# A change to a kernel

A Trainium2 kernel in raw Bass. Each change is traced through the code before it is run; then its result is given, and at the end why.

## The inputs

From the reference program:

~~~python
D_MODEL = 2048
BATCH = 1
SEQ = 256
DEPTH = 1
CHUNK = 64
D_MIX = D_MODEL
HEAD_DIM = 128
LRU_HEADS = 6
D_LRU = LRU_HEADS * HEAD_DIM
CONV_A = 4
LRU_C = 8.0
CONV_GROUPS = 4
D_CONV = CONV_GROUPS * HEAD_DIM
CONV_B = 3
SB_HEADS = 6
D_SB = SB_HEADS * HEAD_DIM
Q_BLOCK = 128
IN_SPLIT_SIZES = (D_LRU, D_LRU, D_CONV, D_CONV, D_CONV, D_SB, D_SB, D_SB)
D_IN = 2 * D_LRU + 3 * D_CONV + 3 * D_SB
N_GROUPS = 4
EXPERTS_PER_GROUP = 8
N_EXPERTS = N_GROUPS * EXPERTS_PER_GROUP
TOP_K = 2
D_EXPERT = 512
ROW_BLOCK = 128
EPS = 1e-6
kernel_name = 'hymba_style_rglru_shortconv_stickbreak_hiermoe'
_drawn_inputs = setup_inputs
def setup_inputs(seed: int = 0) -> dict:
    key = jax.random.key(seed)
    ks = jax.random.split(key, 24)
    f32 = jnp.float32
    nrm = lambda k, shape, sc: jax.random.normal(k, shape, f32) * sc
    u = jax.random.uniform(ks[9], (DEPTH, D_LRU), f32, minval=0.9, maxval=0.999)
    sig = u ** (1.0 / LRU_C)
    lam = jnp.log(sig) - jnp.log1p(-sig)
    return {
        'x': jax.random.normal(ks[0], (BATCH, SEQ, D_MODEL), f32),
        'norm_mix': 1.0 + nrm(ks[1], (DEPTH, D_MODEL), 0.1),
        'w_in': nrm(ks[2], (DEPTH, D_MODEL, D_IN), D_MODEL ** -0.5),
        'conv_a_w': nrm(ks[3], (DEPTH, CONV_A, D_LRU), CONV_A ** -0.5),
        'conv_a_b': nrm(ks[4], (DEPTH, D_LRU), 0.02),
        'lru_wa': nrm(ks[5], (DEPTH, LRU_HEADS, HEAD_DIM, HEAD_DIM), HEAD_DIM ** -0.5),
        'lru_ba': nrm(ks[6], (DEPTH, D_LRU), 0.02),
        'lru_wx': nrm(ks[7], (DEPTH, LRU_HEADS, HEAD_DIM, HEAD_DIM), HEAD_DIM ** -0.5),
        'lru_bx': nrm(ks[8], (DEPTH, D_LRU), 0.02),
        'lru_lam': lam,
        'conv_b_w': nrm(ks[10], (DEPTH, CONV_B, D_CONV), CONV_B ** -0.5),
        'q_norm': 1.0 + nrm(ks[11], (DEPTH, HEAD_DIM), 0.1),
        'k_norm': 1.0 + nrm(ks[12], (DEPTH, HEAD_DIM), 0.1),
        'mix_norm': 1.0 + nrm(ks[13], (DEPTH, D_MIX), 0.1),
        'w_out': nrm(ks[14], (DEPTH, D_MIX, D_MODEL), D_MIX ** -0.5),
        'norm_ffn': 1.0 + nrm(ks[15], (DEPTH, D_MODEL), 0.1),
        'w_router_group': nrm(ks[16], (DEPTH, D_MODEL, N_GROUPS), D_MODEL ** -0.5),
        'b_router_group': nrm(ks[17], (DEPTH, N_GROUPS), 0.01),
        'w_router_expert': nrm(ks[18], (DEPTH, D_MODEL, N_EXPERTS), D_MODEL ** -0.5),
        'b_router_expert': nrm(ks[19], (DEPTH, N_EXPERTS), 0.01),
        'w_gate': nrm(ks[20], (DEPTH, N_EXPERTS, D_MODEL, D_EXPERT), D_MODEL ** -0.5),
        'w_up': nrm(ks[21], (DEPTH, N_EXPERTS, D_MODEL, D_EXPERT), D_MODEL ** -0.5),
        'w_down': nrm(ks[22], (DEPTH, N_EXPERTS, D_EXPERT, D_MODEL), D_EXPERT ** -0.5),
    }
def setup_inputs(seed=0):
    import zlib
    import numpy as np
    out = dict(_drawn_inputs(seed))
    spreads = {}
    factors = {'lru_ba': 8.0, 'lru_bx': 8.0, 'b_router_group': 8.0, 'b_router_expert': 4.225}
    for name, (base, spread) in spreads.items():
        noise = np.random.default_rng([zlib.crc32(name.encode()), seed]).standard_normal(out[name].shape)
        drawn = base * np.exp(spread * noise) if base else spread * noise
        out[name] = __import__('jax').numpy.asarray(drawn.astype(out[name].dtype))
    for name, factor in factors.items():
        out[name] = (out[name] * factor).astype(out[name].dtype)
    return out
~~~

## The kernel

This version passes the check below. Parts that the changes do not touch are left out, as marked.

~~~python
from contextlib import ExitStack
import numpy as np
import concourse.bass as bass
from concourse import mybir
F32 = mybir.dt.float32
F32R = mybir.dt.float32r
BF16 = mybir.dt.bfloat16
I32 = mybir.dt.int32
ALU = mybir.AluOpType
ACT = mybir.ActivationFunctionType
AX = mybir.AxisListType.X
P = 128
EPS = 1e-6
MASKED = -1e30
LRU_C = 8.0
def hymba_layer(nc, x, norm_mix, w_in, conv_a_w, conv_a_b, lru_wa, lru_ba, lru_wx, lru_bx, lru_lam,
                conv_b_w, q_norm, k_norm, mix_norm, w_out, norm_ffn, w_router_group, b_router_group,
                w_router_expert, b_router_expert, w_gate, w_up, w_down, out):
    _, SEQ, D = x.shape
    TILES = SEQ // P
    KC = D // P
# ... lines 22 to 25 left out
    NG = w_router_group.shape[2]
    NE = w_router_expert.shape[2]
# ... lines 28 to 31 left out
    PW = 256
    PIECE = KC * PW * 4
    MIX_RING, MOE_RING = 4, 8
# ... lines 35 to 42 left out
    N_IN = len(order)
    N_OUT = D // PW
# ... lines 45 to 50 stand in the diff
    QUADS = NE // QI
    XQ = 4
    NX = XQ * QI
    NI = NE + NX + QI
    H = KC // 2
    DB = D // 4
# ... lines 57 to 63 left out
    with ExitStack() as ctx:
        def sem(name):
            return ctx.enter_context(nc.semaphore(name))
        base = 16512
        def at(name, shape, dt, offset):
            return nc.alloc_sbuf_tensor_at(name, [P] + shape, dt, offset=base + offset)
# ... lines 70 to 76 left out
        x_acc = at("x_acc", [TILES, D], F32, o)
# ... lines 78 to 112 left out
        scores0 = at("scores0", [2, 2, TILES * P + P], F32, o)
        scores1 = at("scores1", [2, 2, TILES * P + P], F32, o + 6 * SEQ * 4)
# ... lines 115 to 132 stand in the diff
        fold = at("fold", [SLOTS], F32, o + 512)
        iota_s = at("iota_s", [SLOTS], F32, o + 640)
        prm_rows = at("prm_rows", [P], F32, o + 768)
        prm = at("prm", [96], F32, o + 1280)
        gain_ffn = at("gain_ffn", [KC], F32, o + 1664)
        b_rt = at("b_rt", [NG + NE], F32, o + 1728)
# ... lines 139 to 144 left out
        ssq = at("ssq", [TILES, 12], F32, o + 2432)
        sel_b = at("sel_b", [TILES, NE], BF16, o + 2528)
        squares = at("squares", [TILES, PW], F32, o + 2688)
# ... lines 148 to 158 left out
        R_Q, R_K = R_MIX + KC, R_MIX + KC + 1
        R_FFN = R_K + 1
        R_ALL = R_FFN + KC
        prm_sources = [(R_CA, conv_a_w[0].rearrange("j (h p) -> (j h) p", p=P)),
# ... lines 163 to 168 left out
                       (R_Q, q_norm), (R_K, k_norm), (R_FFN, norm_ffn[0].rearrange("(h p) -> h p", p=P))]
        PARS = 16 * len(prm_sources)
        ROUTER_PARS = 16 * 5
        banks = ctx.enter_context(nc.psum_tensor("banks", [P, 8, 512], F32))
        bank = [banks[:, i, :] for i in range(8)]
        AUX = 4
# ... lines 175 to 180 stand in the diff
        piece_in = [sem(f"piece_in{i}") for i in range(MOE_RING)]
        starter_in, lodger_in = sem("starter_in"), sem("lodger_in")
# ... lines 183 to 185 left out
        cross_out, proj_free = sem("cross_out"), sem("proj_free")
        aux_full, aux_free = sem("aux_full"), sem("aux_free")
        act_step, dve_step, pool_step = sem("act_step"), sem("dve_step"), sem("pool_step")
        ssq_ready, var_ready, std_ready = sem("ssq_ready"), sem("var_ready"), sem("std_ready")
# ... lines 190 to 208 left out
        y_sq_last = sem("y_sq_last")
        y_hi_ready = sem("y_hi_ready")
# ... lines 211 to 220 stand in the diff
        silu_ready, hid_ready = sem("silu_ready"), sem("hid_ready")
        y_out_act, y_out_dve = sem("y_out_act"), sem("y_out_dve")
# ... lines 223 to 226 left out
        MOE_ORDER = [6, 7] + [(N_MIX + i) % MIX_RING for i in range(MIX_RING)] + [4, 5]
        MIX_USES = [len(range(i, N_MIX, MIX_RING)) for i in range(MIX_RING)] + [0] * 4
        PER_QUAD = PARTS * QI
        assert PER_QUAD % MOE_RING == 0
        LODGER, STARTER = PARTS - 1, MOE_RING
        AHEAD = [m for m in range(MOE_RING + 2) if m not in (LODGER, STARTER)] + [STARTER, LODGER]
# ... lines 233 to 288 left out
        def aux(u):
            return bank[AUX + u % 4]
        def main_part(n):
            return banks[:, 2 * (n % 2):2 * (n % 2) + 2, 0:PW]
        def cross_part(n):
            return banks[:, 2 * (n % 2):2 * (n % 2) + 2, PW:2 * PW]
        def proj_place(n):
            if order[n] < BLK_V:
# ... lines 297 to 302 stand in the diff
        block = ctx.enter_context(nc.Block())
        @block.sync
        def _(sp):
            for t in range(TILES):
                sp.dma_start(x_acc[:, t, :], x_t[t]).then_inc(x_in[t], 16)
            sp.dma_start(gain_rows[0:KC, :], norm_mix[0].rearrange("(c p) -> c p", p=P)).then_inc(gain_in, 16)
# ... lines 309 to 312 left out
            def router_parameters():
                sp.dma_start(w_rt[:, :, 0:NG], w_router_group[0].rearrange("(c p) g -> p c g", p=P)).then_inc(router_in, 16)
                sp.dma_start(w_rt[:, :, NG:], w_router_expert[0].rearrange("(c p) g -> p c g", p=P)).then_inc(router_in, 16)
                sp.dma_start(b_rt[:, 0:NG], b_router_group.to_broadcast([P, NG])).then_inc(router_in, 16)
                sp.dma_start(b_rt[:, NG:], b_router_expert.to_broadcast([P, NE])).then_inc(router_in, 16)
                sp.dma_start(gain_ffn[:, :], norm_ffn[0].rearrange("(p c) -> p c", c=KC)).then_inc(router_in, 16)
                sp.wait_ge(hT_full, KC // 2)
                sp.dma_start(lru_w[:, 0], lru_wa[0].rearrange("h i j -> i h j")).then_inc(lru_in, 16)
                sp.dma_start(lru_w[:, 1], lru_wx[0].rearrange("h i j -> i h j")).then_inc(lru_in, 16)
            for n in range(N_MIX):
# ... lines 323 to 339 left out
                if n == N_IN + 1:
                    sp.wait_ge(lru_out, 1)
                    for t in range(TILES):
                        sp.dma_start(x_acc[:, t, :], x_t[t]).then_inc(x_again, 16)
            def quad(q, n_extra=None):
                def first_pieces(order):
                    for m in order:
                        k, i = m // PARTS, m % PARTS
                        if slot_of(m) < 2 and m < MOE_RING:
# ... lines 349 to 362 stand in the diff
                        if m == LODGER:
                            dst, landed_in = lodger, lodger_in
                        elif m == STARTER:
                            dst, landed_in = starter, starter_in
                        else:
                            dst, landed_in = ring[place_of(k, i)], piece_in[place_of(k, i)]
                        sp.dma_start(dst[:, :].rearrange("p (c n) -> p c n", n=src.shape[2]),
                                     src).then_inc(landed_in, 16)
                def item_twins(k, e):
                    for part, whole in enumerate((w_gate_p, w_up_p, w_down_p)):
# ... lines 373 to 376 left out
                        else:
                            sp.wait_ge(piece_used, q * PER_QUAD + 2 * (3 * k + part) - 6)
# ... lines 379 to 383 left out
                                                 piece_in[place], 16)
                        else:
# ... lines 386 to 392 stand in the diff
                        item_twins(k, q * QI + k)
                    else:
# ... lines 395 to 402 left out
            sp.wait_ge(table_ready, 1)
# ... lines 404 to 409 left out
            for b in range(8):
                t, n = b // 4, b % 4
                sp.wait_ge(acc_done, (NE - 1) * 8 + (b + 1))
                sp.dma_start(out_t[t][:, n * DB:(n + 1) * DB], x_acc[:, t, n * DB:(n + 1) * DB]).then_inc(out_done, 16)
            sp.wait_ge(out_done, 16 * 8)
        @block.gpsimd
        def _(pool):
            steps = [0]
            def ordered(ins):
                steps[0] += 1
                ins.then_inc(pool_step, 1)
# ... lines 421 to 428 stand in the diff
            pool.memset(ones_b[:, :], 1.0)
            pool.memset(before[:, :], 1.0)
            pool.iota(iota_s[:, :], [[1, SLOTS]], base=1, channel_multiplier=0,
                      allow_small_or_imprecise_dtypes=True)
            pool.iota(iota_e[:, 0:NE], [[1, NE]], base=0, channel_multiplier=0,
                      allow_small_or_imprecise_dtypes=True)
            pool.iota(iota_e[:, NE:NE + NX + QI], [[1, NX + QI]], base=0, channel_multiplier=0,
                      allow_small_or_imprecise_dtypes=True)
            ordered(pool.iota(desc[:, :], [[-1, 12]], base=12, channel_multiplier=0,
# ... lines 438 to 449 stand in the diff
                    ordered(pool.iota(table_scratch[:, 7:8], [[0, 1]], base=0, channel_multiplier=0,
                                      allow_small_or_imprecise_dtypes=True))
            pool.affine_select(out=before[:, :], in_=before[:, :], compare_op=ALU.is_gt, fill=0.0,
                               base=0, pattern=[[1, P]], channel_multiplier=-1).then_inc(consts_ready, 1)
            for t in range(TILES):
                pool.wait_ge(rstd1_ready, t + 1)
                for k in range(2, 4):
                    d = slice(k * D // 4, (k + 1) * D // 4)
                    pool.tensor_scalar(h_tok[:, t, d], x_acc[:, t, d], ssq[:, t, 2:3], None,
# ... lines 459 to 461 left out
            for j in range(HC):
                pool.wait_ge(proj_free, j + 1)
                b = BLK_Q + 2 * j
                square_blocks(temp[:, 2 * j:2 * j + 2, :], proj[:, b:b + 2, :], qk_sq)
            for b in range(HC // 2):
                z = scores[b][:, 0]
                pool.wait_ge(aux_free, U_Z + 2 * b + 2)
                for part in (z[:, :, 0:P], z[:, :, 2 * P:3 * P]):
                    ins = pool.affine_select(out=part, in_=part, compare_op=ALU.is_gt, fill=MASKED,
                                             base=0, pattern=[[0, 2], [-1, P]], channel_multiplier=1)
# ... lines 472 to 487 left out
            pool.wait_ge(proj_free, S_BG)
# ... lines 489 to 492 left out
            for k in range(N_OUT):
                pool.wait_ge(proj_free, N_IN + k + 1)
# ... lines 495 to 500 left out
        def _(act):
            steps = [0]
            def ordered(ins):
                steps[0] += 1
                ins.then_inc(act_step, 1)
                act.wait_ge(act_step, steps[0])
# ... lines 507 to 514 left out
            for t in range(TILES):
                act.wait_ge(x_in[t], 16)
                act.activation(squares_x[:, t, 0:HEAD_ACT[t]], x_acc[:, t, 0:HEAD_ACT[t]], ACT.Square,
                               accum_out=ssq[:, t, 4:5]).then_inc(ssq_ready, 1)
                act.wait_ge((head_sum, var_ready)[t], 1)
# ... lines 520 to 522 left out
            for k in range(2):
                d = slice(k * D // 4, (k + 1) * D // 4)
                act.activation(h_tok[:, 0, d], x_acc[:, 0, d], ACT.Copy, scale=ssq[:, 0, 2:3]).then_inc(h0_ready, 1)
            act.wait_ge(gain_full, 1)
            act.activation(gain_mix[:, :], bank[6][:, 0:KC], ACT.Copy).then_inc(gain_ready, 1)
# ... lines 528 to 536 left out
            def parameters():
                act.wait_ge(aux_full, U_PRM + 1)
                act.activation(prm[:, 0:R_ALL], aux(U_PRM)[:, 0:R_ALL], ACT.Copy).then_inc(aux_free, 1)
                act.wait_ge(aux_free, U_PRM + 1)
                ordered(act.activation(lru_t[:, 0, :], prm[:, R_LAM:R_LAM + HA], ACT.Abs))
                act.activation(lru_t[:, 1, :], lru_t[:, 0, :], ACT.Exp, scale=-1.0).then_inc(lam_exp, 1)
            def split_high(n, quarters=range(4)):
                if 0 in quarters and n > 0:
                    act.wait_ge(piece_in[n % MIX_RING], 16 * (n // MIX_RING + 1))
                for k in quarters:
                    g = 4 * n + k
                    if n == 0:
# ... lines 549 to 555 stand in the diff
                act.wait_ge(quarter_used, 4 * n + 4)
                act.activation(proj_place(n), cross_part(n), ACT.Copy).then_inc(cross_out, 1)
            def stick_scores(b):
                z = scores[b][:, 0]
                act.wait_ge(aux_full, U_Z + 2 * b + 1)
                act.activation(z[:, :, P:3 * P], aux(U_Z + 2 * b)[:, :].rearrange("p (h k) -> p h k", h=2),
                               ACT.Copy, scale=float(P) ** -0.5).then_inc(aux_free, 1)
                act.wait_ge(aux_full, U_Z + 2 * b + 2)
                act.activation(z[:, :, 0:P], aux(U_Z + 2 * b + 1)[:, 0:2 * P].rearrange("p (h k) -> p h k", h=2),
                               ACT.Copy, scale=float(P) ** -0.5).then_inc(aux_free, 1)
# ... lines 566 to 579 left out
            def weights_transposed(h):
                act.wait_ge(aux_full, U_WT + h + 1)
                act.activation(scores[h // 2][:, 1, h % 2, :], aux(U_WT + h)[:, 0:3 * P], ACT.Copy).then_inc(aux_free, 1)
            def attention_out(b):
                act.wait_ge(aux_full, U_PV + b + 1)
                act.activation(proj[:, BLK_Q + 2 * b:BLK_Q + 2 * b + 2, :],
                               aux(U_PV + b)[:, :].rearrange("p (h k) -> p h k", h=2), ACT.Copy).then_inc(aux_free, 1)
            def lru_gates(heads):
                for h in heads:
# ... lines 589 to 592 left out
                    act.activation(lru_u[:, h, :], aux(u)[:, SEQ:2 * SEQ], ACT.Sigmoid,
                                   bias=prm[:, R_BX + h:R_BX + h + 1]).then_inc(aux_free, 1)
# ... lines 595 to 604 left out
            def y_split_high(k):
                act.wait_ge(quarter_used, 4 * (N_IN - 1) + k + 1)
                for need, a, b in Y_RUNS[Y_ORDER[k]]:
                    act.wait_ge(y_norm, need)
                    moved = 4 * (k - Y_ORDER[k])
                    ins = act.activation(y_hi[:, a + moved:b + moved, :], proj[:, y_block(a):y_block(a) + b - a, :], ACT.Copy)
                ins.then_inc(y_hi_ready, 1)
            def after_residual(k):
# ... lines 613 to 619 stand in the diff
            def transposed_x2(k):
# ... lines 621 to 628 stand in the diff
            rstd_c = proj[:, BLK_K:BLK_K + HC, :]
            for n in range(N_MIX):
                if n == N_IN:
# ... lines 632 to 683 left out
                if n == 17:
                    for b in range(HC // 2):
                        attention_out(b)
                    act.wait_ge(proj_free, S_XB)
# ... lines 688 to 713 left out
            act.wait_ge(var_ready, 2)
            act.activation(ssq[:, :, 2:3], ssq[:, :, 1:2], ACT.Sqrt).then_inc(std_ready, 1)
            load_table(ACT.Exp)
            act.wait_ge(sub_ready, 1)
            act.activation(small[:, 0:TILES * NG], small[:, 0:TILES * NG], ACT.Exp).then_inc(e_ready, 1)
            act.wait_ge(sub_ready, 2)
            act.activation(small[:, TILES * NG:2 * TILES * NG], small[:, TILES * NG:2 * TILES * NG], ACT.Exp).then_inc(e_ready, 1)
            load_table(ACT.Silu)
            def item_step(q, k):
                i = q * QI + k
                begins = first_quad(q) and k == 0
                act.wait_ge(piece_used, i * PARTS + half_order(q).index((0, 1)) + 1)
                if not begins:
                    act.wait_ge(fold_full, i)
                act.activation(gate_sb[:, :].rearrange("p (f k) -> p f k", f=FC),
                               b_gate[:, :].rearrange("p (k f) -> p f k", f=FC), ACT.Copy).then_inc(gate_out, 1)
# ... lines 730 to 737 left out
                act.activation(give[k % 2][:, :, :], b_fold[:, 2 * P:4 * P].rearrange("p (t s) -> p t s", t=TILES),
                               ACT.Copy).then_inc(give_ready, 1)
                act.wait_ge(piece_used, i * PARTS + 6)
                act.activation(y_item[k % 2][0:P // 2, :], b_down[0:P // 2, :], ACT.Copy).then_inc(y_out_act, 1)
# ... lines 742 to 752 left out
            act.wait_ge(table_ready, 1)
# ... lines 754 to 759 left out
        def _(dve):
            steps = [0]
            def ordered(ins):
                steps[0] += 1
                ins.then_inc(dve_step, 1)
                dve.wait_ge(dve_step, steps[0])
            def token_rstd(round_):
                dve.wait_ge(std_ready, round_)
# ... lines 768 to 776 stand in the diff
                r, w = ssq[:, t, 2:3], ssq[:, t, 3:4]
                ordered(dve.scalar_tensor_tensor(squares_x[:, t, HEAD_ACT[t]:], x_acc[:, t, HEAD_ACT[t]:], 1.0,
                                                 x_acc[:, t, HEAD_ACT[t]:], ALU.mult, ALU.mult, accum_out=part[:, 1:2]))
                dve.wait_ge(ssq_ready, t + 1)
                dve.tensor_tensor(total, part[:, 0:1], part[:, 1:2], ALU.add).then_inc((head_sum, var_ready)[t], 1)
                dve.wait_ge((head_sum, var_ready)[t], 1)
                ordered(dve.tensor_scalar(var, total, 1.0 / D, EPS, ALU.mult, ALU.add))
# ... lines 784 to 787 left out
                dve.scalar_tensor_tensor(r, w, 1.5, r, ALU.add, ALU.mult).then_inc(rstd1_ready, 1)
                dve.wait_ge(rstd1_ready, t + 1)
            for k in range(2):
                d = slice(k * D // 4, (k + 1) * D // 4)
                dve.tensor_scalar(h_tok[:, 1, d], x_acc[:, 1, d], ssq[:, 1, 2:3], None, ALU.mult).then_inc(h1_ready, 1)
# ... lines 793 to 802 left out
            def softplus_lam():
# ... lines 804 to 810 left out
                for k in range(8, 0, -1):
                    ordered(dve.scalar_tensor_tensor(lru_c[:, :], lru_c[:, :], 1.0 / (2 * k + 1), s2, ALU.add, ALU.mult))
                ordered(dve.scalar_tensor_tensor(lru_c[:, :], lru_c[:, :], 1.0, s_, ALU.add, ALU.mult))
                ordered(dve.tensor_scalar(s2, prm[:, R_LAM:R_LAM + HA], -1.0, 0.0, ALU.mult, ALU.max))
                ordered(dve.scalar_tensor_tensor(lru_c[:, :], lru_c[:, :], 2.0, s2, ALU.mult, ALU.add))
                ordered(dve.tensor_scalar(lru_c[:, :], lru_c[:, :], 2 * LRU_C, None, ALU.mult))
            def split_low(n, quarters=range(4)):
                for k in quarters:
                    g = 4 * n + k
# ... lines 820 to 826 stand in the diff
                dve.wait_ge(cross_out, n + 1)
                dve.tensor_tensor(proj_place(n), proj_place(n), main_part(n), ALU.add).then_inc(proj_free, 1)
            def normalise_qk(pairs):
                for j in pairs:
                    dve.wait_ge(rstd_ready, j + 1)
                    for b in range(2):
                        blk = BLK_Q + 2 * j + b
                        gain = R_Q if blk < BLK_K else R_K
                        ins = dve.scalar_tensor_tensor(proj[:, blk, :], proj[:, blk, :], prm[:, gain:gain + 1],
                                                       temp[:, 2 * j + b, :], ALU.mult, ALU.mult)
                    ins.then_inc(qk_ready, 1)
            def causal_conv(dst, src, taps, tap_col, bias_col, heads, dst0, src0):
                for h in heads:
                    d, s = dst[:, dst0 + h, :], src[:, src0 + h, :]
                    last = tap_col(taps - 1, h)
# ... lines 842 to 854 left out
            def conv_a_heads(j):
                dve.wait_ge(proj_free, S_XA + j + 1)
# ... lines 857 to 884 left out
            def gated_conv(j):
                dve.wait_ge(proj_free, S_BG + 1 + j)
# ... lines 887 to 889 left out
            def residual(k):
                dve.wait_ge(quarter_used, 4 * (N_IN + k) + 4)
# ... lines 892 to 895 left out
                dve.tensor_tensor(dst, dst, cross_part(N_IN + k), ALU.add).then_inc(proj_free, 1)
            y_, w_ = proj[:, BLK_XA:BLK_XA + HA, :], conv_a[:, :, :]
            for n in range(N_MIX):
# ... lines 899 to 931 left out
                if n == 15:
# ... lines 933 to 935 left out
                    dve.scalar_tensor_tensor(w_, w_, 1.0, y_, ALU.add, ALU.mult).then_inc(expm1_ready, 1)
# ... lines 937 to 946 left out
                if n == 20:
                    gated_conv(0)
                    normalise_y(HC // 2, 0, BLK_K, BLK_Q, HA + HB)
                    split_low(N_IN, range(0, 1))
                    y_split_low(0)
                    normalise_y(HA // 2, HC // 2, BLK_XA, BLK_GA, 0)
                if n == N_IN:
                    normalise_y(1, (HC + HA) // 2, BLK_CG, BLK_BG, HA)
                    split_low(n, range(3, 4))
                    y_split_low(2)
                    normalise_y(1, (HC + HA) // 2 + 1, BLK_CG + 2, BLK_BG + 2, HA + 2)
# ... lines 958 to 971 stand in the diff
                n = int(np.prod(shape))
# ... lines 973 to 982 left out
            lg = take(TT, NG + NE)
# ... lines 984 to 989 left out
            cnt, excl, incl = take(NE), take(NE), take(NE)
            ntab = take(2 + NX + QI)
            lg_g, lg_e = lg[:, :, 0:NG], lg[:, :, NG:].rearrange("p t (g j) -> p t g j", g=NG)
            def over_g(a):
                return a.to_broadcast([P, TT, NG])
            def over_e(a):
                return a.unsqueeze(3).to_broadcast([P, TT, NG, EG])
            desc_g = desc[:, 0:NG].unsqueeze(1).to_broadcast([P, TT, NG])
            desc_e = desc[:, 0:EG].unsqueeze(1).unsqueeze(1).to_broadcast([P, TT, NG, EG])
# ... lines 999 to 1005 stand in the diff
            ordered(dve.tensor_reduce(m1, lg_e, AX, ALU.max))
# ... lines 1007 to 1011 left out
            dve.tensor_reduce(g_mark, t4, AX, ALU.max)
            ordered(dve.tensor_reduce(mark, t8, AX, ALU.max))
# ... lines 1014 to 1022 left out
            ordered(dve.tensor_tensor(t8, one1, one2, ALU.add))
            dve.tensor_tensor(sel_b[:, :, :].rearrange("p t (g j) -> p t g j", g=NG), t8, over_e(g_one),
# ... lines 1025 to 1027 left out
            dve.tensor_reduce(pg, g_exp, AX, ALU.add)
            ordered(dve.tensor_scalar(weight1, e_exp, 1.0, None, ALU.add))
            dve.reciprocal(pg, pg)
# ... lines 1031 to 1037 stand in the diff
                r = rank_item[:, :, bass.ds(q * QI, QI)]
                for t in range(TILES):
# ... lines 1040 to 1043 left out
                for t in range(TILES):
                    ins = dve.tensor_scalar(pick[:, t], chosen[:, t], ssq[:, t, 2:3], None, ALU.mult)
                ins.then_inc(pick_ready, 1)
            def choose_gates(q):
                g = gate_item[:, :, bass.ds(q * QI, QI)]
                for t in range(TILES):
                    ins = dve.tensor_tensor(pick_gate[:, t], chosen[:, t],
# ... lines 1051 to 1056 stand in the diff
            ordered(dve.tensor_tensor(one2, one2, over_e(weight2), ALU.mult))
            ordered(dve.tensor_tensor(one1, one1, one2, ALU.add))
            ordered(dve.tensor_tensor(gate_item[:, :, 0:NE].rearrange("p t (g j) -> p t g j", g=NG), over_e(g_one),
# ... lines 1060 to 1063 left out
            by_item = it.unsqueeze(2).to_broadcast([P, M, NE])
            def by_expert(a):
# ... lines 1066 to 1071 stand in the diff
                ordered(dve.tensor_copy(excl, incl))
                ordered(dve.tensor_tensor_scan(incl, excl, excl, 0.0, ALU.add, ALU.max))
# ... lines 1074 to 1077 left out
            def fill_table():
# ... lines 1079 to 1085 left out
                dve.tensor_copy(tab[:, :], ntab[:, 0:2 + NX]).then_inc(table_ready, 1)
# ... lines 1087 to 1095 left out
            def gather_out(q):
                for b in range(4):
                    dve.wait_ge(gath_full, q * 4 + (b + 1))
                    if not first_quad(q) and b == 0:
                        dve.wait_ge(piece_used, q * PER_QUAD - 2)
# ... lines 1101 to 1104 left out
            def accumulate(i, t):
                for n in range(4):
                    dve.wait_ge(comb_full, i * 8 + (4 * t + n + 1))
                    dst = x_acc[:, t, n * DB:(n + 1) * DB]
                    if isinstance(i, int) and i == 0:
                        if t == 0 and n == 0:
                            dve.wait_ge(x2_perm_ready, N_OUT)
                            dve.wait_ge(piece_used, LODGER + 1)
# ... lines 1113 to 1119 left out
            def item_step(q, k, further_quad=False):
# ... lines 1121 to 1125 left out
                dve.wait_ge(piece_used, i * PARTS + 4)
# ... lines 1127 to 1131 left out
                if not begins:
                    dve.wait_ge(piece_used, i * PARTS)
# ... lines 1134 to 1139 left out
                dve.wait_ge(piece_used, i * PARTS + 6)
                dve.tensor_copy(y_item[k % 2][P // 2:P, :], b_down[P // 2:P, :]).then_inc(y_out_dve, 1)
# ... lines 1142 to 1174 left out
        def _(pe):
            def keep_clock(scratch, n):
                for _ in range(n):
                    pe.matmul(scratch[:, 0:P], ident[:, :], ident[:, :], start=True, stop=True)
# ... lines 1179 to 1181 left out
            pe.transpose(bank[6][:, 0:KC], gain_rows[0:KC, :], ident[0:KC, 0:KC]).then_inc(gain_full, 1)
# ... lines 1183 to 1199 left out
            def piece(n, parity, kind):
                if not (isinstance(n, int) and n < 2):
                    pe.wait_ge(proj_free, n - 1)
                for k in range(4):
# ... lines 1204 to 1207 left out
                    if isinstance(n, int) and n == 0:
                        pe.wait_ge(hT_ready, 2 * k + 2)
                    if isinstance(n, int) and n == N_IN - 1 and k == 1:
                        yb_sums(0)
                    if isinstance(n, int) and n == N_IN:
# ... lines 1213 to 1220 stand in the diff
                            w_c, a_c = w_split[:, k, cc], (y_parts if kind == "y" else hT)[:, c]
                            stationary, moving = (w_c, a_c) if kind == "w" else (a_c, w_c)
                            pe.matmul(dst[:, 0:2 * PW], stationary[:, 0, cols], moving.rearrange("p s n -> p (s n)"),
                                      start=(k == 0 and cc == 0), stop=False)
                            ins = pe.matmul(dst[:, PW:2 * PW], stationary[:, 1, cols], moving[:, 0, :],
                                            start=False, stop=(k == 3 and cc == 3))
                    ins.then_inc(quarter_used, 1)
            def pieces(first, last, kind):
# ... lines 1229 to 1314 left out
            piece(19, 1, "w")
            for j in range(HA // 2):
# ... lines 1317 to 1323 stand in the diff
                    pe.wait_ge(aux_free, U_END)
# ... lines 1325 to 1341 stand in the diff
                if k >= 1:
                    transpose_x2(k - 1)
                if k >= 2:
                    logits(k - 2)
# ... lines 1346 to 1364 stand in the diff
            def landed(q, k, part, h):
                if first_quad(q):
                    m = first_piece(k, part, h)
                    if begun(m):
                        pe.wait_ge(starter_in if m == STARTER else lodger_in, 16)
                    else:
                        pe.wait_ge(piece_in[MOE_ORDER[slot_of(m)]], 16 * (uses_of(m) + MIX_USES[MOE_ORDER[slot_of(m)]]))
                elif h == 0 or apart(q, k, part):
# ... lines 1373 to 1384 left out
            def gather(q, blocks=range(4), further_quad=False):
                if first_quad(q):
                    pe.wait_ge(x2_perm_ready, N_OUT)
# ... lines 1388 to 1489 left out
            pe.wait_ge(table_ready, 1)
# ... lines 1491 to 1511 left out
~~~

## The check

Each version is built for the chip and then run in the instruction-level simulator with its race detector on. The run must end, and the outputs must be finite and agree with the reference within bounds. A version can fail by a data race, a semaphore race, a deadlock, NaN or inf, wrong values, a read of memory that it has not written, or a refusal by the build. The simulator fills memory that was never written with NaN and refuses most reads of bytes that still belong to an earlier tile.

## Change 1, to the kernel above

~~~diff
--- before.py
+++ after.py
@@ -45,6 +45,7 @@
     N_MIX = N_IN + N_OUT
     S_XA, S_V, S_GA, S_XB, S_CG, S_BG = 6, 9, 12, 15, 17, 19
     Y_ORDER = (3, 0, 1, 2)
+    LAST_ORDER = (2, 3, 0, 1)
     PARTS = 6
     SLOTS = 32
     QI = 4
@@ -115,18 +116,14 @@
         x2T = at("x2T", [2, 2, SEQ], F32, o + 6 * SEQ * 4)
         cross = at("cross", [NX + QI, NE], F32, o + 6 * SEQ * 4)
         match = at("match", [NX + QI, NE], F32, o + 6 * SEQ * 4 + (NX + QI) * NE * 4)
-        logitsT = at("logitsT", [SEQ], F32, o + 6 * SEQ * 4 + 4 * SEQ * 4)
         chosen = at("chosen", [TILES, QI, SLOTS], F32, o + 6 * SEQ * 4 + 5 * SEQ * 4)
         assert 2 * (NX + QI) * NE <= 5 * SEQ
         o += 12 * SEQ * 4
         ident = at("ident", [P], F32, o)
         ones = at("ones", [P], F32, o + 512)
         NR = NG + NE
-        HALF = P // 2
-        w_rt_all = at("w_rt", [(KC - 1) * NR + HALF], F32, o + 1024)
-        w_rt = w_rt_all[:, 0:KC * NR].rearrange("p (c g) -> p c g", c=KC)
+        w_rt = at("w_rt", [KC, NR], F32, o + 1024)
         small = at("small", [592], F32, o + 1024)
-        fold_halves = at("fold_halves", [NR], F32, o + 1024 + KC * NR * 4 + P)
         o += 1024 + KC * NR * 4 + P + 160
         before = at("before", [P], BF16, o)
         ones_b = at("ones_b", [P], BF16, o + 256)
@@ -175,6 +172,7 @@
         HEAD_ACT = (D // 2, D // 2 + D // 8)
         b_gate, b_up, b_fold = bank[0], bank[1], bank[2]
         b_down = bank[3]
+        b_logits = [bank[AUX + 2], bank[AUX + 3]]
         b_gath, b_up_fold, b_comb = [bank[4], bank[5]], bank[4], bank[4:8]
         x_in, par_in, router_in = [sem(f"x_in{t}") for t in range(TILES)], sem("par_in"), sem("router_in")
         lru_in, x_again, out_done = sem("lru_in"), sem("x_again"), sem("out_done")
@@ -211,10 +209,10 @@
         ssq2_ready = sem("ssq2_ready")
         x2_perm_ready = sem("x2_perm_ready")
         x2T_full, x2T_ready, x2T_used = sem("x2T_full"), sem("x2T_ready"), sem("x2T_used")
-        logitsT_full, logitsT_ready = sem("logitsT_full"), sem("logitsT_ready")
+        x2T_last_full, x2T_last_ready = sem("x2T_last_full"), sem("x2T_last_ready")
         logits_full, e_ready, sub_ready = sem("logits_full"), sem("e_ready"), sem("sub_ready")
         sel_ready, rank_full = sem("sel_ready"), sem("rank_full")
-        table_ready = sem("table_ready")
+        count_ready, table_ready = sem("count_ready"), sem("table_ready")
         piece_used = sem("piece_used")
         gate_folded, fold_full, further_done = sem("gate_folded"), sem("fold_full"), sem("further_done")
         gate_out, up_out = sem("gate_out"), sem("up_out")
@@ -297,6 +295,10 @@
                 return proj[:, order[n]:order[n] + 2, :]
             c0 = (order[n] - BLK_V) * P
             return v_tok[:, :, c0:c0 + PW]
+        def x2T_place(k, c):
+            if k == N_OUT - 1:
+                return bank[AUX + (k + c) % 2][:, 0:SEQ]
+            return bank[AUX + k % 2][:, c * SEQ:(c + 1) * SEQ]
         def y_block(c):
             return BLK_GA + c if c < HA + HB else BLK_Q + c - HA - HB
         Y_RUNS = {3: [(3, 12, 16)], 0: [(5, 0, 4)], 1: [(7, 4, 8)], 2: [(3, 10, 12), (8, 8, 10)]}
@@ -349,14 +351,16 @@
                             sp.wait_ge(y_split, 4)
                         elif m < PARTS + 1 and m != LODGER:
                             sp.wait_ge(lo_ready, 4 * (N_MIX - 6 + slot_of(m)) + 4)
-                        elif m == PARTS + 1:
+                        elif m in (PARTS + 1, STARTER):
                             sp.wait_ge(quarter_used, 4 * N_MIX - 2)
-                        elif m in (MOE_RING + 1, STARTER):
+                        elif m == MOE_RING + 1:
                             sp.wait_ge(quarter_used, 4 * N_MIX)
                         elif m == LODGER:
                             sp.wait_ge(x2_perm_ready, N_OUT)
                             sp.wait_ge(x2T_full, N_OUT)
+                            sp.wait_ge(x2T_last_full, 1)
                             sp.wait_ge(ssq2_ready, N_OUT)
+                            sp.wait_ge(var_ready, 2)
                         else:
                             sp.wait_ge(piece_used, max(e for e in range(m) if not begun(e) and slot_of(e) == slot_of(m)) + 1)
                         src = piece_source(i, k)
@@ -386,7 +390,8 @@
                             sp.dma_start(twin[j][:, :].rearrange("p (c n) -> p c n", n=width),
                                          whole[e]).then_inc(piece_in[MOE_ORDER[2 * j]], 16)
                 if first_quad(q):
-                    first_pieces(AHEAD + list(range(MOE_RING + 2, PER_QUAD)))
+                    first_pieces([m for m in range(PER_QUAD) if m != LODGER][:MOE_RING + 1] + [LODGER]
+                                 + list(range(MOE_RING + 2, PER_QUAD)))
                     return
                 for k in range(QI):
                     if n_extra is None:
@@ -421,8 +426,6 @@
                 pool.wait_ge(pool_step, steps[0])
             pool.memset(ident[:, :], 0.0)
             pool.memset(fold[:, :], 0.0)
-            pool.memset(fold_halves[:, :], 0.0)
-            pool.memset(w_rt_all[:, KC * NR:], 0.0)
             pool.memset(c_eps[:, :], EPS)
             pool.memset(prm_rows[:, :], 0.0).then_inc(consts_ready, 1)
             pool.memset(ones[:, :], 1.0)
@@ -438,12 +441,7 @@
                               allow_small_or_imprecise_dtypes=True))
             pool.affine_select(out=ident[:, :], in_=ident[:, :], compare_op=ALU.not_equal, fill=1.0,
                                base=0, pattern=[[-1, P]], channel_multiplier=1)
-            pool.affine_select(out=fold_halves[:, :], in_=fold_halves[:, :], compare_op=ALU.not_equal, fill=1.0,
-                               base=0, pattern=[[-1, NR]], channel_multiplier=1)
             for j in range(P // SLOTS):
-                if j == 1:
-                    pool.affine_select(out=fold_halves[:, :], in_=fold_halves[:, :], compare_op=ALU.not_equal, fill=1.0,
-                                       base=-HALF, pattern=[[-1, NR]], channel_multiplier=1)
                 pool.affine_select(out=fold[:, :], in_=fold[:, :], compare_op=ALU.not_equal, fill=1.0,
                                    base=-SLOTS * j, pattern=[[-1, SLOTS]], channel_multiplier=1)
                 if j + 1 < P // SLOTS:
@@ -549,7 +547,7 @@
                         act.wait_ge(head_w[k] if k < 3 else piece_in[0], 16)
                     if g >= 4:
                         act.wait_ge(quarter_used, g - 3)
-                    kk = k if n < N_IN else Y_ORDER[k]
+                    kk = k if n < N_IN else Y_ORDER[k if n < N_MIX - 1 else LAST_ORDER[k]]
                     src = ring[n % MIX_RING][:, kk * 4 * PW:(kk + 1) * 4 * PW].rearrange("p (c n) -> p c n", c=4)
                     act.activation(w_hi[:, k], src, ACT.Copy).then_inc(hi_ready, 1)
             def empty_projection(n):
@@ -613,7 +611,7 @@
                 act.wait_ge(proj_free, N_IN + k + 1)
                 if k > 0:
                     act.wait_ge(ssq2_ready, k)
-                for t in range(TILES):
+                for t in range(TILES if k < N_OUT - 1 else 1):
                     ins = act.activation(squares[:, t, :], x_acc[:, t, k * PW:(k + 1) * PW], ACT.Square,
                                          accum_out=ssq[:, t, 4 + k:5 + k])
                 ins.then_inc(ssq2_ready, 1)
@@ -621,8 +619,8 @@
                 act.wait_ge(x2T_full, k + 1)
                 if k >= 2:
                     act.wait_ge(x2T_used, k - 1)
-                for c in range(2):
-                    ins = act.activation(x2T[:, k % 2, c, :], bank[AUX + k % 2][:, c * SEQ:(c + 1) * SEQ], ACT.Copy,
+                for c in range(2 if k < N_OUT - 1 else 1):
+                    ins = act.activation(x2T[:, k % 2, c, :], x2T_place(k, c), ACT.Copy,
                                          scale=prm[:, R_FFN + 2 * k + c:R_FFN + 2 * k + c + 1])
                 ins.then_inc(x2T_ready, 1)
             rstd_a, rstd_b = proj[:, BLK_XA:BLK_XA + HA, :], proj[:, BLK_CG:BLK_CG + HB, :]
@@ -768,9 +766,8 @@
                 r, v, w = ssq[:, :, 2:3], ssq[:, :, 1:2], ssq[:, :, 3:4]
                 ordered(dve.reciprocal(r, r))
                 ordered(dve.tensor_tensor(w, r, r, ALU.mult))
-                ordered(dve.tensor_tensor(w, w, v, ALU.mult))
-                ordered(dve.tensor_scalar(w, w, -0.5, 1.5, ALU.mult, ALU.add))
-                ordered(dve.tensor_tensor(r, r, w, ALU.mult))
+                ordered(dve.scalar_tensor_tensor(w, w, -0.5, v, ALU.mult, ALU.mult))
+                ordered(dve.scalar_tensor_tensor(r, w, 1.5, r, ALU.add, ALU.mult))
             for t in range(TILES):
                 dve.wait_ge(x_in[t], 16)
                 part, total, var = ssq[:, t, 4:6], ssq[:, t, 0:1], ssq[:, t, 1:2]
@@ -820,7 +817,7 @@
                     dve.wait_ge(hi_ready, g + 1)
                     if g >= 4:
                         dve.wait_ge(quarter_used, g - 3)
-                    kk = k if n < N_IN else Y_ORDER[k]
+                    kk = k if n < N_IN else Y_ORDER[k if n < N_MIX - 1 else LAST_ORDER[k]]
                     src = ring[n % MIX_RING][:, kk * 4 * PW:(kk + 1) * 4 * PW].rearrange("p (c n) -> p c n", c=4)
                     dve.tensor_tensor(w_lo[:, k], src, w_hi[:, k].bitcast(F32), ALU.subtract).then_inc(lo_ready, 1)
             def add_projection(n):
@@ -958,14 +955,24 @@
                     y_split_low(3)
                 if n > N_IN:
                     residual(n - N_IN - 1)
+            dve.wait_ge(ssq2_ready, N_OUT - 1)
+            ordered(dve.tensor_reduce(ssq[:, :, 0:1], ssq[:, :, 4:4 + N_OUT - 1], AX, ALU.add))
+            ordered(dve.tensor_scalar(ssq[:, :, 0:1], ssq[:, :, 0:1], 1.0 / D, EPS, ALU.mult, ALU.add))
             residual(N_OUT - 1)
+            last = x_acc[:, 1, (N_OUT - 1) * PW:N_OUT * PW]
+            dve.wait_ge(proj_free, N_MIX)
+            ordered(dve.scalar_tensor_tensor(squares[:, 1, :], last, 1.0, last, ALU.mult, ALU.mult,
+                                             accum_out=ssq[:, 1, 3 + N_OUT:4 + N_OUT]))
             dve.wait_ge(ssq2_ready, N_OUT)
-            ordered(dve.tensor_reduce(ssq[:, :, 0:1], ssq[:, :, 4:4 + N_OUT], AX, ALU.add))
-            dve.tensor_scalar(ssq[:, :, 1:2], ssq[:, :, 0:1], 1.0 / D, EPS, ALU.mult, ALU.add).then_inc(var_ready, 1)
+            dve.scalar_tensor_tensor(ssq[:, :, 1:2], ssq[:, :, 3 + N_OUT:4 + N_OUT], 1.0 / D, ssq[:, :, 0:1],
+                                     ALU.mult, ALU.add).then_inc(var_ready, 1)
+            dve.wait_ge(x2T_last_full, 1)
+            dve.wait_ge(x2T_used, N_OUT - 2)
+            k = N_OUT - 1
+            dve.tensor_scalar(x2T[:, k % 2, 1, :], x2T_place(k, 1), prm[:, R_FFN + 2 * k + 1:R_FFN + 2 * k + 2], None,
+                              ALU.mult).then_inc(x2T_last_ready, 1)
             dve.wait_ge(var_ready, 2)
             token_rstd(2)
-            dve.wait_ge(logitsT_full, 1)
-            dve.tensor_copy(logitsT[:, :], bank[AUX + 2][:, 0:SEQ]).then_inc(logitsT_ready, 1)
             TT = TILES
             small_at = [TT * (NG + NG)]
             def take(*shape):
@@ -999,7 +1006,7 @@
             dve.wait_ge(logits_full, 1)
             dve.wait_ge(router_in, ROUTER_PARS)
             for t in range(TILES):
-                ins = dve.scalar_tensor_tensor(lg[:, t], bank[AUX + 3][:, t * (NG + NE):(t + 1) * (NG + NE)],
+                ins = dve.scalar_tensor_tensor(lg[:, t], b_logits[t][:, 0:NR],
                                                ssq[:, t, 2:3], b_rt[:, :], ALU.mult, ALU.add)
             ordered(ins)
             dve.tensor_reduce(g_max, lg_g, AX, ALU.max)
@@ -1031,7 +1038,6 @@
             ordered(dve.reciprocal(weight1, weight1))
             ranks = rank_item[:, :, 0:NE]
             dve.wait_ge(rank_full, 1)
-            dve.tensor_copy(cnt, bank[5][:, TT * NE:(TT + 1) * NE])
             ordered(dve.scalar_tensor_tensor(ranks, bank[5][:, 0:TT * NE].rearrange("p (t e) -> p t e", t=TT), 1.0,
                                              sel.rearrange("p t g j -> p t (g j)"), ALU.add, ALU.mult))
             def choose(q, mark):
@@ -1051,6 +1057,7 @@
                                             g[:, t].unsqueeze(2).to_broadcast([P, QI, SLOTS]), ALU.mult)
                 ins.then_inc(pick_gate_ready, 1)
             choose(0, 1)
+            dve.tensor_copy(cnt, b_down[:, 0:NE]).then_inc(count_ready, 1)
             ordered(dve.tensor_tensor(weight1, weight1, over_g(pg), ALU.mult))
             dve.tensor_tensor(weight2, weight1, e_exp, ALU.mult)
             ordered(dve.tensor_tensor(one1, one1, over_e(weight1), ALU.mult))
@@ -1066,6 +1073,7 @@
                 return a.unsqueeze(1).to_broadcast([P, M, NE])
             mt, cr = match[:, :, :], cross[:, :, :]
             def count_further_items():
+                dve.wait_ge(count_ready, 1)
                 ordered(dve.tensor_scalar(incl, cnt, float(SLOTS), None, ALU.is_gt))
                 for k in range(2, SEQ // SLOTS):
                     ordered(dve.scalar_tensor_tensor(incl, cnt, float(SLOTS * k), incl, ALU.is_gt, ALU.add))
@@ -1213,8 +1221,9 @@
                         if k == 1:
                             yb_sums(1)
                         pe.wait_ge(y_split, k + 1)
+                    last_out = isinstance(n, int) and n == N_MIX - 1
                     for cc in range(4):
-                        c = 4 * k + cc
+                        c = 4 * (LAST_ORDER[k] if last_out else k) + cc
                         for b in range(2):
                             dst = bank[2 * parity + b]
                             cols = slice(b * P, (b + 1) * P)
@@ -1317,7 +1326,6 @@
                 pe.wait_ge(y_sq, HC // 2 + j + 1)
                 sums(U_YA + j, proj[:, BLK_XA + 2 * j:BLK_XA + 2 * j + 2, :])
             piece(20, 0, "w")
-            logits_bank = bank[AUX + 2]
             def transpose_x2(k):
                 pe.wait_ge(proj_free, N_IN + k + 1)
                 if k == 0:
@@ -1325,17 +1333,23 @@
                 if k >= 2:
                     pe.wait_ge(x2T_ready, k - 1)
                 for c in range(2):
+                    if k == N_OUT - 1 and c == 1:
+                        pe.wait_ge(x2T_ready, k)
                     for t in range(TILES):
-                        ins = pe.transpose(bank[AUX + k % 2][:, c * SEQ + t * P:c * SEQ + (t + 1) * P],
+                        ins = pe.transpose(x2T_place(k, c)[:, t * P:(t + 1) * P],
                                            x_acc[:, t, (2 * k + c) * P:(2 * k + c + 1) * P], ident[:, :])
-                ins.then_inc(x2T_full, 1)
+                    if k == N_OUT - 1 and c == 0:
+                        ins.then_inc(x2T_full, 1)
+                ins.then_inc(x2T_full if k < N_OUT - 1 else x2T_last_full, 1)
             def logits(k):
                 pe.wait_ge(x2T_ready, k + 1)
                 for c in range(2):
-                    first = (2 * k + c) * NR
-                    ins = pe.matmul(logits_bank[HALF * c:HALF * (c + 1), 0:SEQ], w_rt_all[:, first:first + HALF],
-                                    x2T[:, k % 2, c, :], start=(k == 0), stop=(k == N_OUT - 1))
-                ins.then_inc(x2T_used if k < N_OUT - 1 else logitsT_full, 1)
+                    if k == N_OUT - 1 and c == 1:
+                        pe.wait_ge(x2T_last_ready, 1)
+                    for t in range(TILES):
+                        ins = pe.matmul(b_logits[t][:, 0:NR], x2T[:, k % 2, c, t * P:(t + 1) * P], w_rt[:, 2 * k + c, :],
+                                        start=(k == 0 and c == 0), stop=(k == N_OUT - 1 and c == 1))
+                ins.then_inc(x2T_used if k < N_OUT - 1 else logits_full, 1)
             pe.wait_ge(router_in, ROUTER_PARS)
             for k in range(N_OUT):
                 piece(N_IN + k, (N_IN + k) % 2, "y")
@@ -1346,19 +1360,14 @@
             transpose_x2(N_OUT - 1)
             logits(N_OUT - 2)
             logits(N_OUT - 1)
-            pe.wait_ge(logitsT_ready, 1)
-            for t in range(TILES):
-                ins = pe.matmul(bank[AUX + 3][:, t * NR:(t + 1) * NR], logitsT[:, t * P:(t + 1) * P],
-                                fold_halves[:, :], start=True, stop=True)
-            ins.then_inc(logits_full, 1)
-            keep_clock(bank[0], 20)
+            keep_clock(bank[0], 12)
             pe.wait_ge(sel_ready, 1)
             pe.matmul(bank[5][:, 0:NE], before[:, :], sel_b[:, 0, :], start=True, stop=True)
             pe.matmul(bank[5][:, NE:2 * NE], ones_b[:, :], sel_b[:, 0, :], start=True, stop=False)
             pe.matmul(bank[5][:, NE:2 * NE], before[:, :], sel_b[:, 1, :], start=False, stop=True)
-            pe.matmul(bank[5][:, 2 * NE:3 * NE], ones_b[:, :], sel_b[:, 0, :], start=True, stop=False)
-            pe.matmul(bank[5][:, 2 * NE:3 * NE], ones_b[:, :], sel_b[:, 1, :], start=False, stop=True).then_inc(rank_full, 1)
-            keep_clock(bank[0], 10)
+            pe.matmul(b_down[:, 0:NE], ones_b[:, :], sel_b[:, 0, :], start=True, stop=False)
+            pe.matmul(b_down[:, 0:NE], ones_b[:, :], sel_b[:, 1, :], start=False, stop=True).then_inc(rank_full, 1)
+            keep_clock(bank[0], 6)
             def outputs_written(i):
                 pe.wait_ge(y_out_act, i)
                 pe.wait_ge(y_out_dve, i)
~~~

### Trace

1. The hunks in order.
   - `LAST_ORDER = (2, 3, 0, 1)` is added.
   - `logitsT`, `fold_halves` and `w_rt_all` go; `w_rt` becomes a plain [16, 36] tile at the same offset.
   - `b_logits` names banks 6 and 7.
   - Semaphores `logitsT_*` give way to `x2T_last_full`, `x2T_last_ready` and `count_ready`.
   - `x2T_place` places the last transposes in banks 5 and 4.
   - SP: STARTER waits for `4 * N_MIX - 2`; LODGER gains two waits; the issue order changes.
   - Pool: the memsets and selects of removed tiles go.
   - ACT/DVE splits and PE use `LAST_ORDER` on the last piece.
   - The last square and last x2T half are shared between ACT and DVE.
   - `token_rstd` is fused; `cnt` moves to bank 3; logits are accumulated directly.

2. Sizes. N_IN = 5376/256 = 21, N_OUT = 8, N_MIX = 29. The last piece is n = 28, parity 0, banks 0 and 1. `w_rt` takes 16*36*4 = 2304 bytes and `small` 2368, inside the unchanged 2592 after offset 1024. No growth.

3. Does `LAST_ORDER` still pair each weight chunk with its y chunk? `y_split_high` puts source chunks of `Y_ORDER[k]` into y slots 4k to 4k+3. For n = 28, k = 0, both splits read `Y_ORDER[2]` = 1 into `w_hi[:, 0]`/`w_lo[:, 0]`, and PE takes y slots 8 to 11, which hold source quarter 1. For k = 3: `Y_ORDER[1]` = 0, y slots 4 to 7, source quarter 0. They match. `w_split[:, k, cc]` stays indexed by k, and `start` still falls on the first matmul.

4. Is STARTER's earlier load safe? After `quarter_used` 114, two quarters of piece 28 are done. They used `w_split[:, 0:2]` and y slots 8 to 15; slots 0 to 7 are still read. m = 7 keeps the same threshold, so it is safe where it lies over `w_split`'s first half, and STARTER where it lies over y slots 8 to 15. The addresses of `starter` and `ring[4]` are left out. Nothing printed contradicts that layout: each half is 16 KiB, as is a piece, and the reorder releases exactly one half of each.

5. The issue order is now 0, 1, 2, 3, 4, 6, 7, 8, 9, 5, 10 and on. Every piece appears once. The waits before 5 depend on the mix, not on experts, so SP cannot block what it waits for.

6. LODGER. `accumulate` waits for `piece_used` LODGER+1 before first overwriting `x_acc`, so the lodger appears to share `x_acc`. Its last readers are Pool's permutation (`x2_perm_ready` 8), the PE transposes (`x2T_full` 8, then `x2T_last_full` 1), ACT's square of tile 0 (`ssq2_ready` 8), and DVE's square of tile 1. The last is `ordered` before the instruction that raises `var_ready` to 2. All are covered.

7. The last square. DVE waits `ssq2_ready` 7 before reducing columns 4 to 10, and ACT's square 6 needs `proj_free` 28 from `residual(6)`, already issued, and `ssq2_ready` 6 from ACT's own earlier squares. So no cycle there. DVE then writes `squares[:, 1]` and `ssq[:, 1, 11]`; ACT writes tile 0 of each. ACT's earlier writes to `squares[:, 1]` ended at `ssq2_ready` 7. `wait_ge(proj_free, N_MIX)` = 29 covers the residual write. The variance is s11/D + (sum of seven/D + EPS), the former value.

8. The last transposes, k = 7. `x2T_place(7, 0)` is bank 5 and `(7, 1)` bank 4. PE first waits `x2T_ready` 6, so k = 5's bank 5 has been read. Before c = 1 it waits `x2T_ready` 7, so ACT has finished k = 6 in bank 4. c = 0 raises `x2T_full` to 8 and c = 1 raises `x2T_last_full`. ACT reads bank 5 alone, DVE bank 4 alone: no bank collision of the kind the Trainium skill's PSUM page describes.

9. Could this stall? ACT's k = 6 needs `x2T_full` 7 and `x2T_used` 5, both given by PE before `transpose_x2(7)`. DVE's copy needs `x2T_used` 6, given by `logits(5)` in the last loop trip. It writes x2T slot 1, whose k = 5 contents are then consumed. `logits(7)` waits `x2T_ready` 8 for c = 0 and `x2T_last_ready` for c = 1. The chain runs forward only.

10. Logits. At k = 0, c = 0, each t starts its own bank, 6 or 7, so neither `start` clears the other's written-bits; 32 matmuls accumulate and stop at k = 7, c = 1. `transpose_x2(0)`'s wait for `aux_free` U_END precedes them, so earlier aux readers have left both banks. Output [128 tokens, 36], operands fp32 x2T and `w_rt`, loaded under `router_in`. `logits_full` rises on the last matmul. Only then does DVE write `lg` into `small`, over `w_rt`.

11. Fused rstd: w = r*r, w = (w * -0.5) * v, r = (w + 1.5) * r. It equals the old expression, each step ordered.

12. Pool removals. The removed instructions carried no increment. `fold` keeps an ordered iota between selects, and its memset precedes `ordered(pool.iota(desc...))`. The removed zero columns had only the removed 64-column weight slices as printed readers.

13. Counts in bank 3. The bank's projection (n = 27) is read before `proj_free` 28, which PE has waited for. `rank_full` follows the last count matmul, and DVE waits for it before both reads. The ranks in bank 5 are read by an ordered instruction before `choose(0, 1)` releases the gather into banks 4 and 5.

14. Could PE overwrite bank 3 before DVE copies `cnt`? `pick_ready` does rise before that copy, so gathering may start. The first write to `b_down` needs item 0's hidden values, from gathered activations that `gather_out` moves on DVE. That call comes after the copy on DVE, whose queue is strict FIFO per the TensorE page of the Trainium skill, with ordered instructions between. `keep_clock` prints only bank 0 here. The `cnt` consumer waits `count_ready` 1, raised by the copy.

15. The riskiest new access is STARTER's DMA over memory still in use; the wait on 114 with the reordered last piece closes it as far as the lines show. For the bank 3 read, the DVE-fed gather closes it. No fault is established, so the forecast is a pass, with the unseen addresses as the remaining risk.

Verdict before the run: it passes the check (chance of passing: 84 in 100).

### Result

The version passed the check. It also gave the right result on a Trainium2 chip.

## Why change 1 passed

A near version failed with a data race:

~~~text
RaceCondition: Single-core race (core 0)
WRITE(lodger_63) without proper synchronization with prior op READ(x_acc_62) which is DVE instruction #308, but this WRITE is only synchronized with DVE instructions through #307. The current op is SDMA packets on HWDGE queue of SP (qSPDynamicHW) engines 0,1,2,3,4,5,6,7,8,9,10,11,12,13,14,15 (#63 on engine 0).
[cut]
~~~

From that version to this one:

~~~diff
--- before.py
+++ after.py
@@ -361,4 +361,5 @@
                             sp.wait_ge(x2T_last_full, 1)
                             sp.wait_ge(ssq2_ready, N_OUT)
+                            sp.wait_ge(var_ready, 2)
                         else:
                             sp.wait_ge(piece_used, max(e for e in range(m) if not begun(e) and slot_of(e) == slot_of(m)) + 1)
~~~

The place where it could most easily have broken is the lodger's DMA, whose memory overlaps `x_acc`. The change gives `x_acc` a new reader. Before, ACT squared both tiles of the last column block and `ssq2_ready` at `N_OUT` covered it. Now ACT's loop runs `for t in range(TILES if k < N_OUT - 1 else 1)`, and DVE squares `last = x_acc[:, 1, (N_OUT - 1) * PW:N_OUT * PW]`. That DVE read raises only `dve_step`, so neither `ssq2_ready`, `x2_perm_ready`, `x2T_full` nor `x2T_last_full` covers it.

`sp.wait_ge(var_ready, 2)` does. DVE waits on its own step after the square, then issues the instruction with `.then_inc(var_ready, 1)`, the second increment of that semaphore; the first comes from token tile 1 at the head.

The near version lacks exactly this line. Its message names WRITE(lodger_63) against READ(x_acc_62), DVE instruction #308, with the write synchronized only through #307. That fits the square (#308) after the residual add that raises `proj_free` (#307); the message does not print the instructions, so the match is likely.

The rule, which fits the message: a DMA write must be synchronized with each compute engine's last earlier read of the bytes, and a semaphore covers only what precedes its increment.

The trace in hindsight. Step 6 decided it: it listed the last readers of `x_acc`, found the new DVE square, and closed it with `var_ready` at 2. The near run confirms the overlap that step 6 could only call apparent, since `lodger`'s address is left out.

Step 12's "The removed instructions carried no increment" is said of the Pool removals, and the removed Pool memsets and selects indeed carry none.

Steps 4 and 14 rested on left-out lines: the addresses of `starter` and `ring[4]`, and the first write to `b_down`. The pass settles both for the simulator; the chip gave the right result.

To carry over. When part of a buffer's last read moves to another engine, check that every DMA that reuses those bytes also waits on a semaphore raised after that engine's read; the old engine's semaphore no longer covers it.
